# A change to a kernel

A Trainium2 kernel in raw Bass. Each change is traced through the code before it is run; then its result is given, and at the end why.

## The inputs

From the reference program:

~~~python
D_MODEL = 1024
BATCH = 1
SEQ = 1024
DEPTH = 1
RET_HEADS = 4
RET_QK_DIM = D_MODEL // RET_HEADS
RET_V_DIM = 2 * RET_QK_DIM
RET_QK_WIDTH = RET_HEADS * RET_QK_DIM
RET_V_WIDTH = RET_HEADS * RET_V_DIM
RET_CHUNK = 128
ROPE_BASE = 10000.0
LRU_WIDTH = D_MODEL
LRU_BLOCK = 256
LRU_BLOCKS = LRU_WIDTH // LRU_BLOCK
LRU_CONV = 4
LRU_C = 8.0
FFN_HIDDEN = ((8 * D_MODEL // 3 + 255) // 256) * 256
FFN_CONV = 3
NORM_EPS = 1e-6
GN_EPS = 1e-5
IN_SIZES = (RET_QK_WIDTH, RET_QK_WIDTH, RET_V_WIDTH, RET_V_WIDTH, LRU_WIDTH, LRU_WIDTH, D_MODEL, D_MODEL)
IN_WIDTH = sum(IN_SIZES)
SPLIT_POINTS = [int(v) for v in np.cumsum(IN_SIZES)[:-1]]
kernel_name = "hybrid_retention_rglru_convffn"
_drawn_inputs = setup_inputs
def setup_inputs(seed: int = 0) -> dict:
    key = jax.random.key(seed)
    ks = jax.random.split(key, 24)
    f = jnp.float32
    def nrm(k, shape, scale):
        return jax.random.normal(k, shape, f) * scale
    u = jax.random.uniform(ks[12], (DEPTH, LRU_WIDTH), f, 0.9, 0.999)
    a0 = u ** (1.0 / LRU_C)
    return {
        "x": nrm(ks[0], (BATCH, SEQ, D_MODEL), 1.0),
        "in_norm_g": 1.0 + nrm(ks[1], (DEPTH, D_MODEL), 0.02),
        "w_in": nrm(ks[2], (DEPTH, D_MODEL, IN_WIDTH), D_MODEL ** -0.5),
        "ret_gn_g": 1.0 + nrm(ks[3], (DEPTH, RET_V_WIDTH), 0.02),
        "w_ret_o": nrm(ks[4], (DEPTH, RET_V_WIDTH, D_MODEL), RET_V_WIDTH ** -0.5),
        "lru_conv_w": nrm(ks[5], (DEPTH, LRU_CONV, LRU_WIDTH), LRU_CONV ** -0.5),
        "lru_conv_b": nrm(ks[6], (DEPTH, LRU_WIDTH), 0.02),
        "lru_w_a": nrm(ks[7], (DEPTH, LRU_BLOCKS, LRU_BLOCK, LRU_BLOCK), LRU_BLOCK ** -0.5),
        "lru_b_a": nrm(ks[8], (DEPTH, LRU_BLOCKS, LRU_BLOCK), 0.02),
        "lru_w_i": nrm(ks[9], (DEPTH, LRU_BLOCKS, LRU_BLOCK, LRU_BLOCK), LRU_BLOCK ** -0.5),
        "lru_b_i": nrm(ks[10], (DEPTH, LRU_BLOCKS, LRU_BLOCK), 0.02),
        "lru_a_param": jnp.log(a0) - jnp.log1p(-a0),
        "w_rnn_o": nrm(ks[13], (DEPTH, LRU_WIDTH, D_MODEL), LRU_WIDTH ** -0.5),
        "w_out": nrm(ks[14], (DEPTH, D_MODEL, D_MODEL), D_MODEL ** -0.5),
        "ffn_norm_g": 1.0 + nrm(ks[15], (DEPTH, D_MODEL), 0.02),
        "w_up": nrm(ks[16], (DEPTH, D_MODEL, 2 * FFN_HIDDEN), D_MODEL ** -0.5),
        "ffn_conv_w": nrm(ks[17], (DEPTH, FFN_CONV, 2 * FFN_HIDDEN), FFN_CONV ** -0.5),
        "ffn_conv_b": nrm(ks[18], (DEPTH, 2 * FFN_HIDDEN), 0.02),
        "w_down": nrm(ks[19], (DEPTH, FFN_HIDDEN, D_MODEL), FFN_HIDDEN ** -0.5),
        "final_norm_g": 1.0 + nrm(ks[20], (D_MODEL,), 0.02),
    }
def setup_inputs(seed=0):
    import zlib
    import numpy as np
    out = dict(_drawn_inputs(seed))
    spreads = {}
    factors = {'in_norm_g': 3.117,
     'ret_gn_g': 8.0,
     'lru_b_a': 54.286,
     'lru_b_i': 40.632,
     'ffn_norm_g': 11.371,
     'ffn_conv_b': 11.302,
     'final_norm_g': 8.7,
     'lru_conv_b': 3.65}
    for name, (base, spread) in spreads.items():
        noise = np.random.default_rng([zlib.crc32(name.encode()), seed]).standard_normal(out[name].shape)
        drawn = base * np.exp(spread * noise) if base else spread * noise
        out[name] = __import__('jax').numpy.asarray(drawn.astype(out[name].dtype))
    for name, factor in factors.items():
        out[name] = (out[name] * factor).astype(out[name].dtype)
    return out
~~~

## The kernel

This version passes the check below. Parts that the changes do not touch are left out, as marked.

~~~python
import concourse.bass as bass
from concourse import mybir
F32 = mybir.dt.float32
F32R = mybir.dt.float32r
ALU = mybir.AluOpType
ACT = mybir.ActivationFunctionType
P = 128
D = 1024
S = 1024
KT = D // P
HALF = 512
HEADS = 4
# ... lines 13 to 25 left out
D_W = ["b11", "t4", "t2", "t1", "t3", "b22", "b21"]
# ... lines 27 to 35 left out
IN_BLOCKS = 28
W_T, W_L, W_P, W_U, W_C = IN_BLOCKS, 4 * IN_BLOCKS + 1, 7 * IN_BLOCKS, 4 * IN_BLOCKS, 4 * IN_BLOCKS
# ... lines 38 to 40 left out
HI, LO = 0, 1
# ... lines 42 to 54 left out
O_W = ["b11", "b21", "t2", "t1", "b22", "t3", "t4"]
# ... lines 56 to 91 left out
def build(nc, a):
# ... lines 93 to 181 left out
    A11, A12, A22, S2, S1, S3, S4 = 0, 6, 4, 2, 5, 1, 3
    s3f, e = at("s3f", [P, 4, HALF], F32, A + 48 * K1)
    s1f, _ = at("s1f", [P, 4, HALF], F32, e)
    a22f, e = at("a22f", [P, 4, HALF], F32, R0)
    fst, _ = at("fst", [P, 2, 2, 4 + S], F32, e)
    t4x, _ = at("t4x", [P, 2, 4, P], F32R, e)
# ... lines 188 to 194 left out
    U_P1, U_U1, U_P5, U_U2 = 0, 1, 2, 3
# ... lines 196 to 220 left out
    names = """alone const_in cs_in xt0 xt1 xt2 xt3 xt4 xt5 xt6 xt7 raw0 raw1 whi0 whi1 wsp0 wsp1 blk0 blk1 ini
        wa_in wa_hi wa_lo xt1_in xt1_f rb rb_ps
        ss_done std_done rs_done xn_done tr_ps nhi_done nsp_done
# ... lines 224 to 228 left out
        mx_in0 mx_in1 mx_in2 mx_in3 mx_mul mx_f o_ps o_s x_re q_st q_hi o_act x1_done x1_st x1_st2 x1_st3
          a22_in xs_hi xs_lo  s2_f s1_f
        fraw0 fraw1 f_t13 f_t2 f_t4 f_hi f_lo f_pr f_u f_c tap0 tap1 conv_done g_silu a_mul h_st2
        dwr0 dwr1 dw_hi dw_lo dh_hi dh_lo d_b d_ps d_add tq_in tq_st tq_out
         """.split()
    sem = {n: nc.alloc_semaphore(n) for n in names}
    fraw, dwr = ([sem[n + "0"], sem[n + "1"]] for n in ("fraw", "dwr"))
# ... lines 236 to 247 left out
 "whole": ("wa_lo", 1), "neg_in": ("rb_ps", 1), "a12_in": ("rb", 4), "a11_in": ("q_hi", 4), "s4_f": ("nsp_done", 16), "s3_f": ("nhi_done", 16), "out_t": ("sp_st", 2), "out_done": ("const_in", 32)}
# ... lines 249 to 265 left out
    def split_hi(act, pair, slot, n=BE):
        act.wait_ge(raw_in[slot], pair * 32 + 32)
        act.wait_ge(blk[slot], pair + 1)
        act.activation(ws[:, slot, HI, 0:n], raw[:, slot, 0:n], ACT.Copy).then_inc(w_hi[slot], 1)
# ... lines 270 to 280 left out
        pe.matmul(out, w(HI), x(HI), start=first, stop=False, skip_group_check=True)
        pe.matmul(out, w(HI), x(LO), start=False, stop=False, skip_group_check=True)
        return pe.matmul(out, w(LO), x(HI), start=False, stop=last, skip_group_check=True)
    def feature_jobs(pe, slot, src, bank0, before, done, around=None, late_first=False):
# ... lines 285 to 308 left out
    PRODUCTS = [(E_B11, A11), (E_B21, A12), (E_T4, A22), (E_T2, S2), (E_T1, S1), (E_T3, S3), (E_B22, S4)]
# ... lines 310 to 313 left out
    IN_PREP = {"b1": 1, "t4": 2, "t2": 3, "t13": 4, "b22": 5}
# ... lines 315 to 324 left out
    PREP = {(0, "b1"): 1, (1, "b1"): 2, (0, "t4"): 3, (0, "t2"): 4, (1, "t4"): 5, (0, "t13"): 6, (1, "t2"): 7,
            (0, "b22"): 8, (1, "t1"): 9, (1, "t3"): 10, (1, "b22"): 11}
    STEADY = {"b1": 1, "t4": 2, "t13": 3, "t2": 4, "b22": 4}
# ... lines 328 to 332 left out
    COPIES = {(0, U_P1): 1, (0, U_U1): 2, (1, U_P1): 3, (0, U_P5): 4, (0, U_U2): 5, (1, U_P5): 6, (1, U_U1): 7, (1, U_U2): 8}
# ... lines 334 to 361 left out
    def raw_view(u):
        return raw[:, u, :].rearrange("p (k c) -> p k c", k=KT)
    def raw_half(u, cols):
        return raw_view(u)[:, :, cols].rearrange("p (h k) c -> p h k c", h=2)
    M0, M1 = slice(0, P), slice(P, 2 * P)
# ... lines 367 to 410 left out
    with block:
        @block.sync
        def _(sp_):
# ... lines 414 to 430 left out
            sp_.wait_ge(sem["xn_done"], 4)
# ... lines 432 to 586 left out
            def reto_w(i):
# ... lines 588 to 593 left out
                if name[0] == "t":
                    src = scr_q[{"t3": 0, "t1": 1, "t2": 2, "t4": 3}[name], k.start * P:k.stop * P, :]
# ... lines 596 to 647 left out
            def out_w(i):
# ... lines 649 to 653 left out
                if name[0] == "t":
                    src = scr_o[{"t3": 0, "t1": 1, "t2": 2, "t4": 3}[name], k.start * P:k.stop * P, :]
# ... lines 656 to 660 left out
            def load_up(b, u, quarters=range(2)):
                v = w_up.rearrange("(k p) n -> p k n", p=P)
                for q in quarters:
                    sp_.dma_start(raw_view(u)[:, 4 * q:4 * q + 4, :], v[:, 4 * q:4 * q + 4, ds(up_column(b, u), BC)]
                                  ).then_inc(fraw[u], 16)
# ... lines 666 to 710 left out
            def down_w(i):
# ... lines 712 to 717 left out
                if name[0] == "t":
                    src = scr_t[{"t3": 0, "t1": 1, "t2": 2, "t4": 3}[name], k0 * P:(k0 + n) * P, :]
# ... lines 720 to 752 left out
            sp_.wait_ge(sem["x1_st3"], 16)
# ... lines 754 to 784 left out
        def _(pool):
# ... lines 786 to 886 left out
            for j in range(4):
                pool.wait_ge(sem["x1_done"], x1_count(2 * j + 1))
                pool.dma_start(x1_rows[:, 2 * j:2 * j + 2, :], x1[:, 2 * j:2 * j + 2, :]).then_inc(
                    sem[("x1_st", "x1_st", "x1_st2", "x1_st3")[j]], 16)
# ... lines 891 to 895 left out
        def _(pe):
# ... lines 897 to 899 left out
            for t in range(4):
                pe.wait_ge(sem["xn_done"], t + 1)
# ... lines 902 to 925 left out
            def in_product(b, q, u):
# ... lines 927 to 936 left out
                elif q == 2:
                    pe.wait_ge(sem["f_lo"], in_prepared(b, "t4"))
# ... lines 939 to 945 left out
                elif q == 4:
                    if early and b == 0:
                        pe.wait_ge(sem["q_st"], 7)
                    pe.wait_ge(sem["f_lo"], in_prepared(b, "t13"))
# ... lines 950 to 1162 left out
            pe.wait_ge(sem["xn_done"], 8)
# ... lines 1164 to 1181 left out
            def block_waits(b, q, u):
# ... lines 1183 to 1189 left out
                elif q == 2:
                    pe.wait_ge(sem["f_lo"], prepared(b, "t4") + W_L)
                    if not (isinstance(b, int) and b < 2):
                        pe.wait_ge(sem["f_c"], b * 4 - 5 + W_C)
                elif q == 3:
                    pe.wait_ge(sem["f_lo"], prepared(b, "t2") + W_L)
                    pe.wait_ge(sem["f_u"], copied(b, U_P1) + W_U)
                elif q == 4:
                    pe.wait_ge(sem["f_lo"], prepared(b, "t1" if isinstance(b, int) and b == 1 else "t13") + W_L)
# ... lines 1199 to 1218 left out
            pe.wait_ge(sem["xn_done"], 12)
# ... lines 1220 to 1233 left out
            part(1, 2, 1, w=t4x)
# ... lines 1235 to 1274 left out
        def _(act):
# ... lines 1276 to 1286 left out
            def turned_hi(k):
                act.wait_ge(sem["tr_ps"], k + 1)
                act.activation(ax(HI, k, 0), ps[:, k, :], ACT.Copy,
                               scale=prm[:, PRM["in_g"] + k:PRM["in_g"] + k + 1]).then_inc(sem["nhi_done"], 1)
            def late_hi(k):
                act.wait_ge(sem["xt1_f"], k + 1)
                act.activation(ax(HI, k, 1), xt1[:, k, :], ACT.Copy).then_inc(sem["nhi_done"], 1)
# ... lines 1294 to 1296 left out
            act.activation(ws[:, 0, HI, 0:BE // 2], raw[:, 0, 0:BE // 2], ACT.Copy).then_inc(sem["wa_hi"], 1)
# ... lines 1298 to 1302 left out
            act.activation(ws[:, 0, HI, BE // 2:], raw[:, 0, BE // 2:], ACT.Copy).then_inc(w_hi[0], 1)
# ... lines 1304 to 1324 left out
            def prep_hi(b, u, group):
                if group == "b1":
                    src, dst = raw_half(u, M0), wx[:, E_B11:E_B21 + 1, HI, :, :]
                elif group == "t4":
                    src, dst = raw_view(u)[:, 4:8, M0], wx[:, E_T4, HI, :, :]
                elif group == "t13":
# ... lines 1331 to 1337 left out
                elif group == "t2":
                    src, dst = raw_view(u)[:, 0:4, M1], wx[:, E_T2, HI, :, :]
                else:
                    src, dst = raw_view(u)[:, 4:8, M1], wx[:, E_B22, HI, :, :]
                act.activation(dst, src, ACT.Copy).then_inc(sem["f_hi"], 1)
            def comb_hi(dst, src, step):
                act.wait_ge(sem["q_st"], step)
                act.activation(dst, src[:, :, :], ACT.Copy).then_inc(sem["q_hi"], 1)
# ... lines 1346 to 1358 left out
            act.wait_ge(sem["f_t4"], 1)
            prep_hi(0, 0, "t4")
# ... lines 1361 to 1365 left out
            prep_hi(0, 0, "t13")
            def in_copy(b, u, which):
# ... lines 1368 to 1371 left out
                act.activation(ub[:, which, :], ps[:, 4 * u + BANKS[q], :], ACT.Copy).then_inc(sem["f_u"], 1)
            IN_FUNC = {"g": ACT.Silu, "m": ACT.Sigmoid, "gr": ACT.Gelu_apprx_tanh}
            def in_out(b):
# ... lines 1375 to 1380 left out
                if kind == "g":
                    for m in range(2):
                        act.wait_ge(sem["o_act"], ACTED[b] + m + 1)
                        c = PRM["gn_g"] + (IN_COL[b] - COL_G) // P + m
                        act.activation(ost[:, u, m, :], ost[:, u, m, :], ACT.Copy, scale=prm[:, c:c + 1]).then_inc(
# ... lines 1386 to 1389 left out
            in_copy(0, 0, U_P1)
            comb_hi(sc4[:, LO, :, :], caf, 7)
            prep_hi(0, 0, "b22")
            for b in range(IN_BLOCKS):
                u, more = b % 2, b + 1 < IN_BLOCKS
                early = b == 0 or IN_KIND[b - 1] == "xr"
                if b:
# ... lines 1397 to 1400 left out
                    in_copy(b, u, U_P1)
                if more:
# ... lines 1403 to 1408 left out
                    act.wait_ge(sem["f_t4"], b + 2)
                    act.wait_ge(sem["f_pr"], produced(b, 2, True))
                    prep_hi(b + 1, 1 - u, "t4")
# ... lines 1412 to 1420 left out
                if more:
                    act.wait_ge(sem["f_t13"], b + 2)
                    act.wait_ge(sem["f_pr"], produced(b, 5, True))
                    prep_hi(b + 1, 1 - u, "t13")
            def evac_v(i, half, tiles):
                n = i - V_PAIRS[0]
                for t in tiles:
# ... lines 1428 to 1431 left out
                    act.activation(ost[:, half, t // 2, (t % 2) * HALF:(t % 2 + 1) * HALF], ps[:, t, :], ACT.Copy,
# ... lines 1433 to 1438 left out
            for n in range(LRU_BLOCKS):
# ... lines 1440 to 1450 left out
                act.activation(gws[:, HI, :], graw[:, :], ACT.Copy).then_inc(sem["gw_hi"], 1)
# ... lines 1452 to 1454 left out
                act.activation(xcs[:, HI, :, :], xc[:, u, :, :], ACT.Copy).then_inc(sem["x_hi"], 1)
# ... lines 1456 to 1481 left out
            def yr_hi(t):
                act.wait_ge(sem[f"ys_in{t % 2}"], 16 * (t // 2 + 1))
                alone(act)
                act.activation(yr[:, :, HI, t, :], stg[:, t % 2, :].rearrange("p (h c) -> p h c", h=2), ACT.Copy).then_inc(sem["ys_hi"], 1)
# ... lines 1486 to 1499 left out
            def qk_hi(r):
# ... lines 1501 to 1504 left out
                act.activation(qkvs[:, slot, HI, QK_COLS], qkv[:, slot, QK_COLS], ACT.Copy).then_inc(sem["qhi"], 1)
            def v_hi(r):
                slot = r % 2
                act.activation(qkvs[:, slot, HI, V_COLS], qkv[:, slot, V_COLS], ACT.Copy).then_inc(sem["vhi"], 1)
# ... lines 1509 to 1520 left out
            def first_b1_hi(b):
                act.wait_ge(fraw[b], 32)
                act.activation(bx[:, b, :, HI, :, :], raw_half(b, M0), ACT.Copy).then_inc(sem["f_hi"], 1)
            def reto_w_hi(i):
# ... lines 1525 to 1530 left out
                act.activation(wsr[u][:, HI, :, :], out_raw(i), ACT.Copy).then_inc(late_sem("rw_hi"), 1)
            R_LOADS = {0: "y11", 1: "y22", 6: "y12"}
            R_FROM = {2: (1, "s2"), 3: (0, "s1"), 4: (2, "s3"), 5: (1, "s4")}
            def reto_y_hi(i):
# ... lines 1535 to 1542 left out
                act.activation(ysr[u][:, HI, :, :], yq[q][:, k, :], ACT.Copy).then_inc(late_sem("ry_hi"), 1)
# ... lines 1544 to 1550 left out
            for r in range(32):
# ... lines 1552 to 1554 left out
                act.activation(ktm[:, slot, HI, :], ps[:, 1, 0:QK], ACT.Copy).then_inc(sem["km_hi"], 1)
                act.wait_ge(sem["sc_mk"], r + 1)
                act.activation(scs[:, slot, HI, :], sc[:, slot, :], ACT.Copy).then_inc(sem["sc_hi"], 1)
                if 1 <= r < 31:
                    qk_hi(r + 1)
                if r:
                    deviation(r - 1)
                if 1 <= r < 31:
                    v_hi(r + 1)
                if r:
                    normalise(r - 1)
                if j < 7:
                    act.wait_ge(sem["t_done"], h * 7 + j + 1)
                    act.activation(state_s[:, slot, HI, :, :], state[:, :, :], ACT.Copy).then_inc(sem["s_hi"], 1)
                if j == 3 and h < 3:
                    pair, s_ = rnno_pair(h + 1)
                    act.wait_ge(raw_in[s_], pair * 32 + 32)
                    act.wait_ge(blk[s_], pair + 1)
                    act.activation(ws[:, s_, HI, 0:BE // 2], raw[:, s_, 0:BE // 2], ACT.Copy).then_inc(late_sem("w_hi_a"), 1)
                if j == 5 and h < 3:
                    pair, s_ = rnno_pair(h + 1)
                    act.activation(ws[:, s_, HI, BE // 2:], raw[:, s_, BE // 2:], ACT.Copy).then_inc(w_hi[s_], 1)
                if r == 29:
                    reto_w_hi(0)
                if r == 31:
                    reto_y_hi(0)
            reto_w_hi(1)
            reto_y_hi(1)
            deviation(31)
            normalise(31)
            def reto_copy(p):
                half, n = ((1, 0), (0, 0), (1, 1), (0, 1))[p]
                act.wait_ge(*late_count("r_b", 4 * p + 4))
                for q in range(2):
                    act.activation(yacc[:, 4 * n + 2 * q:4 * n + 2 * q + 2, half * HALF:(half + 1) * HALF],
                                   ps[:, D_BANK[p] + 2 * q:D_BANK[p] + 2 * q + 2, :], ACT.Copy).then_inc(sem["r_cp"], 1)
            def out_y_hi(i):
                p, c, k = out_at(i)
                u = i % 2
                act.wait_ge(*((sem["mx_f"], 2 * c + 2), (sem["mx_f"], 6 + 2 * c), (sem["o_s"], 2 * c + 2), (sem["o_s"], c + 5),
                              (sem["o_s"], c + 7), (sem["o_s"], 2 * c + 1), (sem["mx_f"], 10 + 2 * c))[p])
                act.activation(ysr[u][:, HI, :, :], mq[:, O_FORM[p], k, :], ACT.Copy).then_inc(late_sem("ry_hi"), 1)
            for i in range(2, R_CHUNKS):
                reto_w_hi(i)
                reto_y_hi(i)
                if i in (5, 9, 13, 17):
                    reto_copy(i // 4 - 1)
            def norm2(t):
                act.wait_ge(sem["x1_done"], x1_count(t))
                norm_scale_act(act, x1, t, sem["ss_done"], sem["std_done"], xn1, KT)
            for i in range(R_CHUNKS, R_CHUNKS + O_CHUNKS):
                reto_w_hi(i)
                out_y_hi(i)
                if i == R_CHUNKS + 9:
                    first_b1_hi(0)
                elif i == R_CHUNKS + 10:
                    first_b1_hi(1)
                if i == R_CHUNKS + 11:
                    norm2(0)
                    norm2(1)
                elif i == R_CHUNKS + 12:
                    norm2(2)
                    norm2(3)
            half_of = [None]
            gcol = [prm[:, PRM["ffn_g"] + k:PRM["ffn_g"] + k + 1] for k in range(KT)]
            def turned(n):
                act.wait_ge(sem["tr_ps"], 8 + n)
            def s_hi(slot, src, ready):
                for c in range(2):
                    ready(c)
                    act.activation(xs[:, slot, HI, 2 * c:2 * c + 2, :], src[:, 2 * c:2 * c + 2, :], ACT.Copy).then_inc(
                        sem["xs_hi"], 1)
            for k in range(4):
                turned(k + 1)
                act.activation(a11f[:, k, :], ps[:, k, :], ACT.Copy, scale=gcol[k]).then_inc(late_sem("a11_in"), 1)
            s_hi(A11, a11f, lambda c: act.wait_ge(*late_count("a11_in", 2 * c + 2)))
            norm2(4)
            for k in range(4):
                turned(4 + k + 1)
                act.activation(a12f[:, k, :], ps[:, k, :], ACT.Copy, scale=gcol[4 + k]).then_inc(late_sem("a12_in"), 1)
            norm2(5)
            act.wait_ge(sem["x1_st"], 32)
            s_hi(A12, a12f, lambda c: act.wait_ge(*late_count("a12_in", 2 * c + 2)))
            for t in range(6, 8):
                norm2(t)
# ... lines 1640 to 1645 stand in the diff
                act.wait_ge(sem["f_pr"], produced(b, q) + W_P)
                if isinstance(b, int) and b == 1:
                    if which == U_U1:
                        dst = u1x
                        act.wait_ge(sem["xs_lo"], 14)
                    else:
                        act.wait_ge(sem["f_c"], {U_P1: 1, U_P5: 2, U_U2: 3}[which] + W_C)
# ... lines 1653 to 1667 stand in the diff
            s_hi(S1, s1f, lambda c: act.wait_ge(sem["s1_f"], c + 1))
            s_hi(S3, s3f, lambda c: act.wait_ge(*late_count("s3_f", 2 * c + 2)))
            copy_u(0, 0, U_U1)
            prep_hi(1, 1, "t2")
            copy_u(1, 1, U_P1)
            copy_u(0, 0, U_P5)
            prep_hi(0, 0, "b22")
            prep_hi(1, 1, "t1")
            act.wait_ge(sem["xs_lo"], 12)
            s_hi(S4, a12f, lambda c: act.wait_ge(*late_count("s4_f", c + 1)))
            copy_u(0, 0, U_U2)
            prep_hi(1, 1, "t3")
            copy_u(1, 1, U_P5)
            copy_u(1, 1, U_U1)
            act.wait_ge(sem["f_pr"], produced(0, 6) + W_P)
            prep_hi(1, 1, "b22")
            def conv_first(b, u):
                for m in range(2):
                    act.wait_ge(sem["f_c"], b * 4 + (3 + m) + W_C)
                    if u == 0:
                        if not (isinstance(b, int) and b == 0):
                            act.wait_ge(sem["a_mul"], b // 2 if isinstance(b, int) else half_of[0])
                    elif not (isinstance(b, int) and b == 1):
                        act.wait_ge(sem["h_st2"], (b - 1) * 8)
                    c = (b + m) if u == 0 else (b + (21 + m))
                    act.activation((vt if u else gt)[:, m, :], fst[:, u, m, 4:], ACT.Identity,
                                   scale=prm[:, ds(c * 3 + (2 + PRM["fconv_w"]), 1)],
                                   bias=prm[:, ds(c + PRM["fconv_b"], 1)]).then_inc(sem["tap0"], 1)
            def silu_gate(b):
                for m in range(2):
                    act.wait_ge(sem["conv_done"], b * 2 + (m + 1))
                    act.activation(gt[:, m, :], gt[:, m, :], ACT.Silu).then_inc(sem["g_silu"], 1)
            def next_b1_hi(b, u):
                act.wait_ge(fraw[1 - u], (b + 1 if u else b) * 16 + 32)
                act.wait_ge(sem["f_pr"], produced(b, 1) + W_P)
                prep_hi(b + 1, 1 - u, "b1")
            def next_t4_hi(b, u):
                act.wait_ge(sem["f_t4"], b + 2 + W_T)
                act.wait_ge(sem["f_pr"], produced(b, 2) + W_P)
                prep_hi(b + 1, 1 - u, "t4")
            def next_t13_hi(b, u):
                act.wait_ge(sem["f_t13"], b + 2 + W_T)
                act.wait_ge(sem["f_pr"], produced(b, 5) + W_P)
                prep_hi(b + 1, 1 - u, "t13")
            conv_first(0, 0)
            next_b1_hi(1, 1)
            copy_u(1, 1, U_U2)
            next_t4_hi(1, 1)
            next_t13_hi(1, 1)
            def steady(b, u, more=True):
                second = isinstance(b, int) and b == 2
                act.wait_ge(sem["f_t2"], b + 1 + W_T)
                act.wait_ge(sem["f_pr"], produced(b - 1, 6) + W_P)
                prep_hi(b, u, "t2b22")
                if second:
                    copy_u(b, u, U_P1)
                conv_first(b - 1, 1 - u)
                if not second:
                    copy_u(b, u, U_P1)
                if second:
                    next_b1_hi(b, u)
                    copy_u(b, u, U_U1)
                    copy_u(b, u, U_P5)
                    next_t4_hi(b, u)
                    silu_gate(0)
                else:
                    if more:
                        next_b1_hi(b, u)
                        next_t4_hi(b, u)
                    else:
                        down_w_hi(0)
                    copy_u(b, u, U_U1)
                    copy_u(b, u, U_P5)
                    if not more:
                        down_h_hi(0)
                    if u:
                        silu_gate(b - 1)
                copy_u(b, u, U_U2)
                if more:
                    next_t13_hi(b, u)
            def down_w_hi(i):
# ... lines 1749 to 1755 left out
                act.activation(wsd[u][:, HI, 0:n, :], raw[:, u, 0:n * HALF].rearrange("p (k c) -> p k c", k=n), ACT.Copy
# ... lines 1757 to 1761 left out
            def down_h_hi(i):
# ... lines 1763 to 1775 left out
                act.activation(hsd[u][:, HI, 0:n, :], hq[q][:, k0:k0 + n, :], ACT.Copy).then_inc(sem["dh_hi"], 1)
# ... lines 1777 to 1805 left out
        def _(dve):
# ... lines 1807 to 1822 left out
            for t in range(4):
                norm_apply_dve(dve, x_in, xn_in, t, sem["std_done"], sem["rs_done"], sem["xn_done"])
# ... lines 1825 to 1838 left out
                dve.reciprocal(rms_rs[:, t:t + 1], rms_rs[:, t:t + 1]).then_inc(sem["rs_done"], 1)
                dve.wait_ge(sem["rs_done"], t + 1)
# ... lines 1841 to 1866 left out
            def combine_t13(b, u, loaded=None):
                r = raw_view(u)
                if loaded:
                    dve.wait_ge(*loaded)
                else:
                    dve.wait_ge(fraw[u], (b - u) * 16 + 32)
                dve.tensor_tensor(tt[u][:, :, :, :], raw_half(u, M1), r[:, 0:4, :].rearrange("p k (m c) -> p m k c", m=2),
                                  ALU.subtract).then_inc(sem["f_t13"], 1)
            def combine_t2(b, u, w_t=W_T):
                r = raw_view(u)
                dve.wait_ge(sem["f_t13"], b + 1 + w_t)
                dve.tensor_tensor(r[:, 0:4, M1], r[:, 4:8, M1], tt[u][:, 0, :, :], ALU.subtract).then_inc(sem["f_t2"], 1)
            def combine_t4(b, u, w_t=W_T, lo=None):
                r = raw_view(u)
                dve.wait_ge(sem["f_t2"], b + 1 + w_t)
                dve.wait_ge(sem["f_lo"], lo if lo else prepared(b, "b1") + W_L)
                dve.tensor_tensor(r[:, 4:8, M0], r[:, 4:8, M0], r[:, 0:4, M1], ALU.subtract).then_inc(sem["f_t4"], 1)
            def prep_lo(b, u, group, hi_count=None):
                first = isinstance(b, int) and b < 2 and hi_count is None
                dve.wait_ge(sem["f_hi"], hi_count if hi_count else prepared(b, "t2" if group == "t2b22" else group) + W_L)
                if group == "b1":
                    src, dst, hi = raw_half(u, M0), wx[:, E_B11:E_B21 + 1, LO, :, :], wx[:, E_B11:E_B21 + 1, HI, :, :]
                elif group == "t4" and first and b == 1:
                    src, dst, hi = raw_view(u)[:, 4:8, M0], t4x[:, LO, :, :], t4x[:, HI, :, :]
                elif group == "t4":
                    src, dst, hi = raw_view(u)[:, 4:8, M0], wx[:, E_T4, LO, :, :], wx[:, E_T4, HI, :, :]
                elif group == "t13":
                    src, dst, hi = tt[u][:, :, :, :], wx[:, E_T1:E_T3 + 1, LO, :, :], wx[:, E_T1:E_T3 + 1, HI, :, :]
                elif group == "t1":
                    src, dst, hi = tt[u][:, 0, :, :], wx[:, E_T1, LO, :, :], wx[:, E_T1, HI, :, :]
                elif group == "t3":
                    src, dst, hi = tt[u][:, 1, :, :], wx[:, E_T3, LO, :, :], wx[:, E_T3, HI, :, :]
                elif group == "t2b22":
                    src, dst, hi = raw_half(u, M1), wx[:, E_T2:E_B22 + 1, LO, :, :], wx[:, E_T2:E_B22 + 1, HI, :, :]
                elif group == "t2":
                    src, dst, hi = raw_view(u)[:, 0:4, M1], wx[:, E_T2, LO, :, :], wx[:, E_T2, HI, :, :]
                else:
                    src, dst, hi = raw_view(u)[:, 4:8, M1], wx[:, E_B22, LO, :, :], wx[:, E_B22, HI, :, :]
                dve.tensor_tensor(dst, src, hi.bitcast(F32), ALU.subtract).then_inc(sem["f_lo"], 1)
# ... lines 1906 to 1943 left out
            combine_t13(0, 0, (raw_in[0], IN_PAIRS[0] * 32 + 32))
# ... lines 1945 to 1951 left out
            prep_lo(0, 0, "b1", 1)
            combine_t4(0, 0, 0, 1)
# ... lines 1954 to 1956 left out
            prep_lo(0, 0, "t4", 2)
            prep_lo(0, 0, "t2", 3)
            step_done(6)
            comb_lo(sc1[:, LO, :, :], cbf, sc1[:, HI, :, :], 3)
            prep_lo(0, 0, "t13", 4)
            comb_lo(sc4[:, HI, :, :], caf, sc4[:, LO, :, :], 4)
            prep_lo(0, 0, "b22", 5)
# ... lines 1964 to 1967 left out
            def in_c(b, u, n):
                pair, kind = in_pair(b)[0], IN_KIND[b]
                if n == 0:
# ... lines 1971 to 1977 left out
                    m, half, x, y = 0, 0, ps[:, 4 * u + 1, :], ub[:, U_P1, :]
# ... lines 1979 to 1995 left out
            for b in range(IN_BLOCKS):
                u, more, before = b % 2, b + 1 < IN_BLOCKS, IN_KIND[b - 1] if b else None
                if b:
                    prep_lo(b, u, "t2b22", in_prepared(b, "t2"))
                if more:
                    pair, slot = in_pair(b + 1)
                    combine_t13(b + 1, 1 - u, (raw_in[slot], pair * 32 + 32))
# ... lines 2003 to 2008 left out
                if more:
                    prep_lo(b + 1, 1 - u, "b1", in_prepared(b + 1, "b1"))
                    combine_t4(b + 1, 1 - u, 0, in_prepared(b + 1, "b1"))
                    prep_lo(b + 1, 1 - u, "t4", in_prepared(b + 1, "t4"))
# ... lines 2013 to 2022 left out
                if more:
                    prep_lo(b + 1, 1 - u, "t13", in_prepared(b + 1, "t13"))
# ... lines 2025 to 2127 left out
            def first_b1_lo(b):
                dve.wait_ge(sem["f_hi"], prepared(b, "b1") + W_L)
                dve.tensor_tensor(bx[:, b, :, LO, :, :], raw_half(b, M0), bx[:, b, :, HI, :, :].bitcast(F32),
# ... lines 2131 to 2232 left out
            def reto_last(t):
                dve.wait_ge(*late_count("r_ps", t + 1))
                dve.tensor_tensor(yacc[:, t, HALF:], yacc[:, t, HALF:], ps[:, t, :], ALU.add).then_inc(sem["acc"], 1)
            def out_y_lo(i):
                p, c, k = out_at(i)
                u = i % 2
                dve.wait_ge(*late_count("ry_hi", i + 1))
                dve.tensor_tensor(ysr[u][:, LO, :, :], mq[:, O_FORM[p], k, :], ysr[u][:, HI, :, :].bitcast(F32),
                                  ALU.subtract).then_inc(late_sem("ry_lo"), 1)
            def out_lo(i):
                reto_w_lo(i)
                out_y_lo(i)
            def out_s3(c):
                k = slice(2 * c, 2 * c + 2)
                dve.wait_ge(sem["mx_f"], 14 + 2 * c)
                dve.wait_ge(*late_count("ry_lo", R_CHUNKS + c + 1))
                dve.tensor_tensor(mq[:, Q_A11, k, :], mq[:, Q_A11, k, :], mq[:, Q_A21, k, :], ALU.subtract).then_inc(sem["o_s"], 1)
            def out_s2(c):
                k = slice(2 * c, 2 * c + 2)
                dve.wait_ge(sem["o_s"], 2 * c + 1)
                dve.tensor_tensor(mq[:, Q_S2, k, :], mq[:, Q_A22, k, :], mq[:, Q_A11, k, :], ALU.subtract).then_inc(sem["o_s"], 1)
            def out_s1(c):
                k = slice(2 * c, 2 * c + 2)
                dve.wait_ge(sem["o_s"], 2 * c + 2)
                dve.tensor_tensor(mq[:, Q_A21, k, :], mq[:, Q_A21, k, :], mq[:, Q_A22, k, :], ALU.add).then_inc(sem["o_s"], 1)
            def out_s4(c):
                k = slice(2 * c, 2 * c + 2)
                dve.wait_ge(sem["o_s"], 2 * c + 2)
                dve.wait_ge(*late_count("ry_lo", R_CHUNKS + 2 + c + 1))
                dve.tensor_tensor(mq[:, Q_A12, k, :], mq[:, Q_A12, k, :], mq[:, Q_S2, k, :], ALU.subtract).then_inc(sem["o_s"], 1)
            def out_add(p, half, n, q):
                dve.wait_ge(sem["o_ps"], 4 * p + 2 * q + 2)
                dve.wait_ge(sem["x_re"], 16 * half + 16)
                t, bank, cols = 4 * half + 2 * q, O_BANK[p] + 2 * q, slice(n * HALF, (n + 1) * HALF)
                dve.tensor_tensor(x1[:, t:t + 2, cols], x1[:, t:t + 2, cols], ps[:, bank:bank + 2, :], ALU.add
                                  ).then_inc(sem["x1_done"], 1)
            def out_last(t):
                p = len(O_W) - 1
                dve.wait_ge(sem["o_ps"], 4 * p + t + 1)
                dve.tensor_tensor(x1[:, 4 + t, 0:HALF], x1[:, 4 + t, 0:HALF], ps[:, O_BANK[p] + t, :], ALU.add
                                  ).then_inc(sem["x1_done"], 1)
            def norm2(t):
                norm_apply_dve(dve, x1, xn1, t, sem["std_done"], sem["rs_done"], sem["xn_done"], KT)
            def s_lo(slot, src, c, count):
                dve.wait_ge(sem["xs_hi"], count)
                k = slice(2 * c, 2 * c + 2)
                dve.tensor_tensor(xs[:, slot, LO, k, :], src[:, k, :], xs[:, slot, HI, k, :].bitcast(F32),
                                  ALU.subtract).then_inc(sem["xs_lo"], 1)
            i = R_CHUNKS
            out_lo(i)
            mixed(10)
            mixed(11)
            for t in range(4):
                reto_last(t)
            out_lo(i + 1)
            for n in range(12, 16):
                mixed(n)
            out_lo(i + 2)
            out_s3(0)
            out_s2(0)
            out_lo(i + 3)
            out_s3(1)
            out_s2(1)
            out_add(0, 0, 0, 0)
            out_lo(i + 4)
            out_add(0, 0, 0, 1)
            out_lo(i + 5)
            out_s1(0)
            out_s1(1)
            out_lo(i + 6)
            out_add(1, 0, 0, 0)
            out_add(1, 0, 0, 1)
            out_lo(i + 7)
            out_s4(0)
            out_add(2, 0, 1, 0)
            out_add(2, 0, 1, 1)
            out_s4(1)
            out_lo(i + 8)
            out_add(3, 1, 1, 0)
            out_add(3, 1, 1, 1)
# ... lines 2313 to 2319 stand in the diff
            out_add(4, 0, 1, 0)
            out_add(4, 0, 1, 1)
            out_lo(i + 11)
            first_b1_lo(0)
            norm2(0)
            norm2(1)
            out_lo(i + 12)
            out_add(5, 1, 1, 0)
            out_add(5, 1, 1, 1)
            norm2(2)
            norm2(3)
            out_lo(i + 13)
            first_b1_lo(1)
            combine_t4(0, 0)
            s_lo(A11, a11f, 0, 1)
            out_last(0)
            s_lo(A11, a11f, 1, 2)
            out_last(1)
# ... lines 2338 to 2353 stand in the diff
                dve.scalar_tensor_tensor(out=s3f[:, k, :], in0=ps[:, (5, 2, 3, 6)[k], :], scalar=neg_g[:, k:k + 1],
                                         in1=a11f[:, k, :], op0=ALU.mult, op1=ALU.add).then_inc(late_sem("s3_f"), 1)
            def combine_s2(c):
                k = slice(2 * c, 2 * c + 2)
                dve.wait_ge(*late_count("s3_f", 2 * c + 2))
                dve.wait_ge(sem["xs_lo"], 5 + c)
                dve.tensor_tensor(a22f[:, k, :], a22f[:, k, :], s3f[:, k, :], ALU.subtract).then_inc(sem["s2_f"], 1)
            for k in range(4):
                combine_s3(k)
# ... lines 2363 to 2378 stand in the diff
            def add_c11(b, u):
                dve.wait_ge(sem["f_pr"], produced(b, 1) + W_P)
                dve.wait_ge(sem["f_u"], copied(b, U_P1) + W_U)
                dve.tensor_tensor(fst[:, u, 0, 4:4 + HALF], ps[:, 4 * u + 1, :], ub[:, U_P1, :], ALU.add).then_inc(sem["f_c"], 1)
            def add_c22_c21(b, u):
                dve.wait_ge(sem["f_u"], copied(b, U_U2) + W_U)
                dve.tensor_tensor(fst[:, u, 1, 4 + HALF:], ub[:, U_U2, :], ub[:, U_P5, :], ALU.add).then_inc(sem["f_c"], 1)
                dve.tensor_tensor(fst[:, u, 0, 4 + HALF:], ps[:, 4 * u + 3, :], ub[:, U_U2, :], ALU.add).then_inc(sem["f_c"], 1)
            def add_c12(b, u):
                dve.wait_ge(sem["f_pr"], produced(b, 6) + W_P)
                dve.tensor_tensor(fst[:, u, 1, 4:4 + HALF], ps[:, 4 * u + 2, :],
                                  u1x if isinstance(b, int) and b == 1 else ub[:, U_U1, :], ALU.add).then_inc(sem["f_c"], 1)
            def conv_tap(b, u, m, q):
                dst, src = (vt if u else gt)[:, m, :], fst[:, u, m, 4 - q:4 - q + S]
                c = (b + m) if u == 0 else (b + (21 + m))
                if q == 1:
                    dve.wait_ge(sem["tap0"], b * 2 + (m + 1))
                else:
                    dve.wait_ge(sem["tap1"], b * 2 + (m + 1))
                dve.scalar_tensor_tensor(out=dst, in0=src, scalar=prm[:, ds(c * 3 + (2 - q + PRM["fconv_w"]), 1)],
                                         in1=dst, op0=ALU.mult, op1=ALU.add).then_inc(
                    sem["tap1" if q == 1 else "conv_done"], 1)
            def multiply(g):
                dve.wait_ge(sem["g_silu"], g * 2 + 2)
                dve.wait_ge(sem["conv_done"], g * 4 + 4)
                dve.tensor_tensor(vt[:, :, :], vt[:, :, :], gt[:, :, :], ALU.mult).then_inc(sem["a_mul"], 1)
            s_lo(S1, s1f, 1, 10)
            add_c11(0, 0)
            prep_lo(1, 1, "t2")
            s_lo(S3, s3f, 0, 11)
            s_lo(S3, s3f, 1, 12)
            for c in range(2):
                k = slice(2 * c, 2 * c + 2)
                dve.tensor_tensor(a12f[:, k, :], a12f[:, k, :], a22f[:, k, :], ALU.subtract).then_inc(late_sem("s4_f"), 1)
            prep_lo(0, 0, "b22")
            prep_lo(1, 1, "t1")
            s_lo(S4, a12f, 0, 13)
            s_lo(S4, a12f, 1, 14)
            add_c22_c21(0, 0)
            prep_lo(1, 1, "t3")
            add_c12(0, 0)
            prep_lo(1, 1, "b22")
            def body(b, u, more=True):
                v = 1 - u
                if more:
                    combine_t13(b + 1, v)
                    combine_t2(b + 1, v)
                conv_tap(b - 1, v, 0, 1)
                add_c11(b, u)
                if more:
                    prep_lo(b + 1, v, "b1")
                    combine_t4(b + 1, v)
                conv_tap(b - 1, v, 0, 2)
                if more:
                    prep_lo(b + 1, v, "t4")
                else:
                    down_w_lo(0)
                conv_tap(b - 1, v, 1, 1)
                conv_tap(b - 1, v, 1, 2)
            def ending(b, u, more=True):
                if not more:
                    down_h_lo(0)
                add_c22_c21(b, u)
                if more:
                    prep_lo(b + 1, 1 - u, "t13")
                add_c12(b, u)
            def steady(g, u, more=True):
                b = g * 2 + u
                prep_lo(b, u, "t2b22")
                body(b, u, more)
                if u == 0:
                    multiply(g - 1)
                ending(b, u, more)
            def down_w_lo(i):
                p, c, k0, n = down_at(i)
                u = i % 2
                dve.wait_ge(sem["dw_hi"], i + 1)
                dve.tensor_tensor(wsd[u][:, LO, 0:n, :], raw[:, u, 0:n * HALF].rearrange("p (k c) -> p k c", k=n),
                                  wsd[u][:, HI, 0:n, :].bitcast(F32), ALU.subtract).then_inc(sem["dw_lo"], 1)
            def down_h_lo(i):
# ... lines 2459 to 2463 left out
            combine_t13(2, 0)
            combine_t2(2, 0)
            prep_lo(2, 0, "b1")
            combine_t4(2, 0)
            conv_tap(0, 0, 0, 1)
            add_c11(1, 1)
            prep_lo(2, 0, "t4")
            add_c22_c21(1, 1)
            conv_tap(0, 0, 0, 2)
            prep_lo(2, 0, "t13")
            add_c12(1, 1)
            prep_lo(2, 0, "t2b22")
# ... lines 2476 to 2512 left out
                dve.reciprocal(rms_rs[:, t:t + 1], rms_rs[:, t:t + 1]).then_inc(sem["rs_done"], 1)
                dve.wait_ge(sem["rs_done"], 2 * KT + n + 1)
# ... lines 2515 to 2622 left out
~~~

## The check

Each version is built for the chip and then run in the instruction-level simulator with its race detector on. The run must end, and the outputs must be finite and agree with the reference within bounds. A version can fail by a data race, a semaphore race, a deadlock, NaN or inf, wrong values, a read of memory that it has not written, or a refusal by the build. The simulator fills memory that was never written with NaN and refuses most reads of bytes that still belong to an earlier tile. The race detector takes semaphore waits and drains, with what follows from them, as order. Queue order serves between TensorE's matmuls and transposes, except in the row-tile case below; on another engine it does not order a compute instruction's write after an earlier compute instruction's read, whatever the distance. It also counts as data races, when nothing orders them, two engines on one PSUM bank and 32-partition quadrant, reads included; two matmuls from different row tiles of one tiling mode into one bank and quadrant; and two Pool instructions in which different Q7 cores both read or both write the same 16 partitions, the cores being counted from each operand's start partition. A wait on an engine's compute instruction covers its earlier compute instructions. Most reads of SBUF or PSUM bytes last written under another tensor's name are refused, padding included.

## Change 1, to the kernel above

~~~diff
--- before.py
+++ after.py
@@ -1640,6 +1640,10 @@
             act.wait_ge(sem["f_t4"], 1 + W_T)
             prep_hi(0, 0, "t4")
             prep_hi(0, 0, "t2")
+            act.wait_ge(sem["f_t4"], 2 + W_T)
+            act.wait_ge(sem["x1_st3"], 16)
+            act.wait_ge(sem["xn_done"], 12)
+            act.activation(t4x[:, HI, :, :], raw_view(1)[:, 4:8, M0], ACT.Copy).then_inc(sem["f_hi"], 1)
             def copy_u(b, u, which):
                 q = (0, 3, 4, 5)[which]
                 dst = ub[:, which, :]
@@ -1653,15 +1657,12 @@
                 elif which < 2 and not (isinstance(b, int) and b == 0):
                     act.wait_ge(sem["f_c"], b * 4 - (3 if which == 0 else 0) + W_C)
                 act.activation(dst, ps[:, 4 * u + BANKS[q], :], ACT.Copy).then_inc(sem["f_u"], 1)
-            copy_u(0, 0, U_P1)
             act.wait_ge(sem["x1_st2"], 16)
             for k in range(4):
                 turned(8 + k + 1)
                 act.activation(a22f[:, k, :], ps[:, (2, 3, 6, 7)[k], :], ACT.Copy, scale=gcol[4 + k]).then_inc(sem["a22_in"], 1)
             s_hi(A22, a22f, lambda c: act.wait_ge(sem["a22_in"], 2 * c + 2))
-            act.wait_ge(sem["f_t4"], 2 + W_T)
-            act.wait_ge(sem["x1_st3"], 16)
-            act.activation(t4x[:, HI, :, :], raw_view(1)[:, 4:8, M0], ACT.Copy).then_inc(sem["f_hi"], 1)
+            copy_u(0, 0, U_P1)
             prep_hi(0, 0, "t13")
             s_hi(S2, a22f, lambda c: act.wait_ge(sem["s2_f"], c + 1))
             act.wait_ge(sem["f_pr"], produced(1, 1) + W_P)
@@ -2313,7 +2314,6 @@
             out_lo(i + 9)
             dve.tensor_scalar(neg_g[:, :], prm[:, PRM["ffn_g"]:PRM["ffn_g"] + KT], -1.0, None, ALU.mult).then_inc(
                 late_sem("neg_in"), 1)
-            dve.wait_ge(fraw[0], 32)
             combine_t13(0, 0)
             combine_t2(0, 0)
             out_lo(i + 10)
@@ -2338,16 +2338,17 @@
             norm2(4)
             out_last(2)
             out_last(3)
+            combine_t13(1, 1)
             norm2(5)
-            combine_t13(1, 1)
             combine_t2(1, 1)
+            combine_t4(1, 1)
             s_lo(A12, a12f, 0, 3)
             s_lo(A12, a12f, 1, 4)
             for t in range(6, 8):
                 norm2(t)
             prep_lo(0, 0, "t4")
             prep_lo(0, 0, "t2")
-            combine_t4(1, 1)
+            prep_lo(1, 1, "t4")
             dve.wait_ge(*late_count("neg_in", 1))
             def combine_s3(k):
                 dve.wait_ge(sem["tr_ps"], 20 + k + 1)
@@ -2363,16 +2364,17 @@
             s_lo(A22, a22f, 0, 5)
             s_lo(A22, a22f, 1, 6)
             combine_s2(0)
-            prep_lo(1, 1, "t4")
             combine_s2(1)
-            s_lo(S2, a22f, 0, 7)
-            s_lo(S2, a22f, 1, 8)
-            prep_lo(0, 0, "t13")
-            for c in range(2):
+            def combine_s1(c):
                 k = slice(2 * c, 2 * c + 2)
                 dve.wait_ge(sem["s2_f"], c + 1)
                 dve.tensor_tensor(s1f[:, k, :], a11f[:, k, :], a22f[:, k, :], ALU.add).then_inc(sem["s1_f"], 1)
+            s_lo(S2, a22f, 0, 7)
+            combine_s1(0)
+            s_lo(S2, a22f, 1, 8)
+            prep_lo(0, 0, "t13")
             s_lo(S1, s1f, 0, 9)
+            combine_s1(1)
             dve.wait_ge(sem["s1_f"], 2)
             dve.wait_ge(sem["f_pr"], produced(1, 2) + W_P)
             dve.memset(fst[:, :, :, 0:4], 0.0)
~~~

### Trace

1. Hunks in order.
 - ACT: the `t4x` HI copy moves before `copy_u` and the A22 copies, and gains a wait on `xn_done` 12. It keeps its waits on `f_t4` 2 and `x1_st3` 16.
 - ACT: `copy_u(0, 0, U_P1)` moves after `s_hi(A22...)`.
 - DVE: an explicit wait on `fraw[0]` 32 goes.
 - DVE: `combine_t13(1, 1)` moves before `norm2(5)`, `combine_t4(1, 1)` moves before the A12 residues, and `prep_lo(1, 1, "t4")` moves before `combine_s3`.
 - DVE: the S1 sums become `combine_s1(0)` after S2 residue 0 and `combine_s1(1)` after S1 residue 0.

2. Are the counts still true? `f_hi` runs b1(0)=1, b1(1)=2, (0,t4)=3, (0,t2)=4, (1,t4)=5, (0,t13)=6, as `PREP` states. `f_lo` keeps the same order. `f_t13`, `f_t2` and `f_t4` still rise for block 0 and then block 1. `xs_hi` is A22 5,6; S2 7,8; S1 9,10. `f_u` still receives P1 first.

3. The removed wait: `combine_t13(0, 0)` has `loaded=None`, so it waits for `fraw[0]` at (0-0)*16+32 = 32 itself. Nothing is lost.

4. Can `t4x` overwrite x1 that is still being read? It starts 8 KiB after `R0`, behind `a22f`, and its wait on `x1_st3` points to x1 tile 6 or 7. The base is left out. The readers are the Pool store, the ACT norm and DVE `norm2(6)`/`norm2(7)`. The old place came after `turned(12)`; now `f_t4` 2 arrives before those DVE reads, so the count 12 decides.

5. If the first norm gave `xn_done` 8, then 12 would cover tiles 0 to 3 only. The printed first norm applies `range(4)`, SP waits for 4, and `turned` starts at `tr_ps` 8, which is eight feature groups of four tiles. The other four tiles go through `xt1` and reach ACT through `late_hi`. The PE waits are 8 and then 12, around the two halves of the second transpose. Hence `norm2(0)` gives 5, `norm2(3)` gives 8, `norm2(4)` gives 9 and `norm2(7)` gives 12. The wait covers all DVE reads, and through them the ACT statistics. `x1_st3` covers the Pool read.

6. LO half: `prep_lo(1, 1, "t4")` waits for `f_hi` 5+113 = 118, from the ACT copy that waited for `xn_done` 12. That also orders DVE's own x1 reads before its LO write.

7. Does that form a cycle? ACT issues `norm2(6)` and `norm2(7)` before its new wait. DVE before its `norm2(7)` needs `xs_hi` 4, earlier on ACT, plus `fraw[1]` 32, already required by ACT's `first_b1_hi(1)` ahead of `first_b1_lo(1)`, and `f_lo` 2+113, which `first_b1_lo(1)` gives. DVE then gives 12, ACT gives `f_hi` 3 to 5, and DVE's three `prep_lo` calls pass. None needs A22.

8. Raw slot 1: `combine_t2` waits for `f_t13` 2 with base 28, covering the reads of M1. `combine_t4` waits for `f_t2` 2 and for `f_lo` of (1,b1), which covers both the HI and LO reads of M0. The `t4x` source is ordered by `f_t4` 2. `tt[1]` is written after `out_last(3)`, so all out products (`o_ps` 28) are finished; its address is left out.

9. Late P1 copy: does PE need `f_u` 1 before the A22 transposes? The printed use is q == 3, which also needs S2, made after A22. The A22 transposes are read from banks 2, 3, 6, 7 and the next group from 5, 2, 3, 6. Bank 1 holds the product that `add_c11` adds to the P1 copy. P1's bank and the PE lines around the transposes are left out; no printed wait closes a cycle. Later ACT work still follows the copy.

10. S1: `combine_s1(0)` needs `s2_f` 1 and reads a11f and the first S2 half; its `s1f` write follows `combine_s3(3)`, hence `tr_ps` 24. `xs_hi` 7 already follows ACT's P1 copy and the t13 copy. ACT's S1 c=0 needs `s1_f` 1 and gives `xs_hi` 9. DVE residue 9 passes, `combine_s1(1)` gives `s1_f` 2, ACT c=1 gives 10, and `s_lo(S1, s1f, 1, 10)` follows. No mutual wait arises. `produced(1, 1)`, ahead of S1 on ACT, uses `bx` and A12, both ready.

11. `fst` over `t4x`: the memset still waits for `produced(1, 2)`, the product reading `t4x`, before `add_c11(0, 0)`. The moved instructions keep their operands, and none is GpSimd work on PSUM.

12. Forecast: a pass. The riskiest access is the early `t4x` HI write over x1, closed by `xn_done` 12 with `x1_st3` 16. What remains is the hidden PE waits and the bank of P1.

Verdict before the run: it passes the check (chance of passing: 83 in 100).

### Result

The version passed the check.

## Why change 1 passed

A near version failed with a data race:

~~~text
RaceCondition: Single-core race (core 0)
READ(x1_107) without proper synchronization with prior op WRITE(t4x_122) which is Activation instruction #800, but this READ is only synchronized with Activation instructions through #795.
Prior Instruction I-9985 : ACT Activation wait:S[x1_st3]>=16 out=[dt.float32r@t4x_122_set:[[1024, 128], [1, 512]]] in=[dt.float32@raw_58_set+3072:[[4096, 128], [256, 4], [1, 128]], 0, 1, 0] func=ActivationFunctionType.Copy  update:S[f_hi]++1
[cut]
~~~

From that version to this one:

~~~diff
--- before.py
+++ after.py
@@ -1643,4 +1643,5 @@
             act.wait_ge(sem["f_t4"], 2 + W_T)
             act.wait_ge(sem["x1_st3"], 16)
+            act.wait_ge(sem["xn_done"], 12)
             act.activation(t4x[:, HI, :, :], raw_view(1)[:, 4:8, M0], ACT.Copy).then_inc(sem["f_hi"], 1)
             def copy_u(b, u, which):
~~~

The change copies the block-1 t4 weights into `t4x` earlier on ScalarE, before the A22 copies. `t4x` lies over bytes of x1: the near version's message pairs a WRITE of `t4x_122` with a READ of `x1_107`. In the kernel before the change, the copy stood after `turned(8 + k + 1)` for four k. There its wait on `f_t4` 2 already covered VectorE's x1 reads, because `combine_t4(1, 1)` stood after `norm2(6)` and `norm2(7)` in VectorE's order. The waits of `turned(9)` to `turned(12)`, on `tr_ps` 17 to 20, likely covered them too; the PE lines that would show it are left out.

Moved ahead of them, the copy has only `f_t4` 2 and `x1_st3` 16. `f_t4` 2 now comes from `combine_t4(1, 1)`, which VectorE issues before `norm2(6)` and `norm2(7)`, and `x1_st3` covers only the Pool store. The near version has exactly that, and its message says the x1 read is synchronised with Activation only through #795 while the write is #800. The reader is not named; it is likely VectorE's read in one of those two norms.

`act.wait_ge(sem["xn_done"], 12)` restores the order: the norms of tiles 4 to 7 bring the count to 12, so VectorE has finished reading x1 before `t4x` is written. The rule, from the check and the message, is that only semaphore waits and drains, with what follows from them, order two engines; the Trainium skill's overview page likewise calls unsynchronised access to the same memory a real hazard.

On a chip. No chip run of this version is shown, and a pass in the simulator leaves that open.

The trace in hindsight. The forecast was right. Steps 4 and 5 decided it: the early `t4x` write over x1, and the count 12 as the last of the eight second-norm tiles after the four of the first norm. The near version's race confirms both the overlap and the need for the wait. Step 4 had left the base of `t4x` open; the message settles that it overlaps x1. Steps 8 and 9 rested on left-out lines, the address of `tt[1]`, the PE waits around the transposes and the bank of P1; the pass settles these for the simulator. Step 5 inferred the 8 and 12 split partly from PE lines printed without their surroundings.

To carry over. When a write into a buffer that overlays another tensor is moved ahead of a group of waits, or when the instruction that signals one of its own waits is moved earlier, check which waits covered the old tensor's last reads on other engines, and count whether a wait at the new place covers the last of them.
